# A change to a kernel

A Trainium2 kernel in raw Bass. Each change is traced through the code before it is run; then its result is given, and at the end why.

## The inputs

From the reference program:

~~~python
D_MODEL = 1024
BATCH = 1
SEQ = 1024
DEPTH = 1
DEC_BATCH = 8
DEC_SEQ = 8
PAST_LEN = 1024
PAGE_SIZE = 128
D_ATTN = D_MODEL // 2
D_SSM = D_MODEL - D_ATTN
H_A = 4
DV = D_ATTN // H_A
DQK = DV // 2
Q_BLOCK = 128
SSM_CH = 16
SSM_GROUPS = D_SSM // SSM_CH
SSM_P = 64
PEER_HEADS = 8
PEER_KEYS = 128
PEER_EXPERTS = PEER_KEYS * PEER_KEYS
PEER_TOPK = 16
PEER_DKEY = 256
PEER_DHALF = PEER_DKEY // 2
PEER_BLOCK = 128
ALPHA = (2.0 * DEPTH) ** 0.25
BETA = (8.0 * DEPTH) ** -0.25
EPS = 1e-5
MASK_VALUE = -1e30
kernel_name = "hymba_diffattn_s5_peer_step"
~~~

The reference program's inputs, by name, type and shape:

~~~text
x_prompt: float32 [1, 1024, 1024]
x_sample: float32 [8, 8, 1024]
cache_k: float32 [1, 80, 128, 4, 2, 64]
cache_v: float32 [1, 80, 128, 4, 128]
state_ssm_re: float32 [1, 8, 32, 64]
state_ssm_im: float32 [1, 8, 32, 64]
page_table: int32 [8, 8]
w_in: float32 [1, 1024, 2048]
lambda_q1: float32 [1, 64]
lambda_k1: float32 [1, 64]
lambda_q2: float32 [1, 64]
lambda_k2: float32 [1, 64]
attn_subln_g: float32 [1, 128]
ssm_lambda_re: float32 [1, 32, 64]
ssm_lambda_im: float32 [1, 32, 64]
ssm_log_dt: float32 [1, 32]
ssm_b_re: float32 [1, 32, 64, 16]
ssm_b_im: float32 [1, 32, 64, 16]
ssm_c_re: float32 [1, 32, 16, 64]
ssm_c_im: float32 [1, 32, 16, 64]
ssm_d: float32 [1, 32, 16]
ssm_w_glu: float32 [1, 512, 512]
ssm_b_glu: float32 [1, 512]
w_out: float32 [1, 1024, 1024]
ln1_g: float32 [1, 1024]
ln1_b: float32 [1, 1024]
peer_w_q: float32 [1, 1024, 2048]
peer_q_g: float32 [1, 256]
peer_sub_keys: float32 [1, 8, 2, 128, 128]
peer_u: float32 [1, 16384, 1024]
peer_v: float32 [1, 16384, 1024]
ln2_g: float32 [1, 1024]
ln2_b: float32 [1, 1024]
~~~

## The kernel

This version passes the check below. Parts that the changes do not touch are left out, as marked.

~~~python
# ... lines 1 to 3 stand in the diff
import concourse.bass as bass
from concourse import mybir
from concourse.alu_op_type import AluOpType as ALU
F32 = mybir.dt.float32
I32 = mybir.dt.int32
U32 = mybir.dt.uint32
ACT = mybir.ActivationFunctionType
X = mybir.AxisListType.X
P = 128
DM = 1024
KC = DM // P
SEQ = 1024
NT = SEQ // P
DB, DS = 8, 8
SR = DB * DS
TR = SEQ + SR
DA = 512
H = 4
DQ = 64
DV = 128
G, C, SP_ = 32, 16, 64
GP = G // 2
L = 8
NCH = SEQ // L
NC = NCH + DB
PAST = 1024
PG = 8
EH = 8
TOP = 16
NK = EH * TOP
NKEY = 128
EPS = 1e-5
ALPHA = 2.0 ** 0.25
LAM_INIT = 0.8 - 0.6 * math.exp(0.0)
SLOPE = [2.0 ** (-8.0 * (h + 1) / H) for h in range(H)]
QSCALE = [DQ ** -0.5 / s for s in SLOPE]
MASKED = -1e34
LOW = -3.0e38
WB = SEQ - P
RING = 6
# ... lines 44 to 49 left out
        self.eng, self.sem, self.n = eng, sem, 0
# ... lines 51 to 57 left out
def build(nc, a, o):
    with ExitStack() as top:
# ... lines 60 to 62 left out
        def sem(name):
            if name not in sems:
                sems[name] = top.enter_context(nc.semaphore(name))
            return sems[name]
        ident = sb("ident", [P, P])
        kT = sb("kT", [P, H, TR])
        vrows = sb("vrows", [P, NT + 1, DA])
        neglam = sb("neglam", [P, 1])
        UV = sb("UV", [P, RING, 2 * DM])
        D = sb("D", [P, RING, SR])
# ... lines 73 to 78 left out
        bias = sb("bias", [P, SEQ + DS])
        subg = sb("subg", [P, DV])
        gk = sb("gk", [P, 2])
        id2 = sb("id2", [P, SR])
        small = sb("small", [P, 64])
# ... lines 84 to 101 left out
        bg = sb("bg", [P, 4])
        lamw = sb("lamw", [P, DQ])
        lams = sb("lams", [P, 4])
        psum = top.enter_context(nc.psum_tensor("psum", [P, 8, 512], F32))
        bank = [psum[:, i, :] for i in range(8)]
        scr_q = nc.dram_tensor("scr_q", (P, H, TR), F32, kind="Internal").ap()
        scr_s = nc.dram_tensor("scr_s", (P, H, TR), F32, kind="Internal").ap()
        scr_u = nc.dram_tensor("scr_u", (G, C, L, NC), F32, kind="Internal").ap()
# ... lines 110 to 122 left out
        w_tmp = cut(uvf, 2048, KC, DM)
# ... lines 124 to 126 left out
        kst = cut(home, 6656, 4, 256)
        tAB = cut(lngf, 0, 4, 8 * NCH)
        sS = vrows[:, 2:4, :].rearrange("p t n -> p (t n)").rearrange("p (q n) -> p q n", q=4)
        gate = vrows[:, 4:6, :].rearrange("p t n -> p (t n)").rearrange("p (q n) -> p q n", q=4)
        wg = cut(lngf, 2048, 4, DA)
        CP = zx[:, :].rearrange("p (n i m c) -> p n i m c", n=2, i=GP, m=L + 1)
# ... lines 133 to 138 left out
        BB = cut(zz, 1328, 2, GP, C)
# ... lines 140 to 145 left out
        T = bigA.rearrange("p (g c) -> p g c", g=G)
        W = zy[:, 0:2 * GP * P].rearrange("p (i n c) -> p i n c", i=GP, n=2)
        HP = zy[:, :].rearrange("p (n i c) -> p n i c", n=2, i=GP)
        K0 = tAB[0:C, :, :].rearrange("c a b -> c (a b)").rearrange("c (g m d) -> c g m d", g=G, m=L)
        V = kT[:, :, :].rearrange("p h t -> p (h t)").rearrange("p (n i c) -> p n i c", n=2, i=GP)
        U = vrows[:, :, :].rearrange("p t n -> p (t n)")[:, 0:G * NC].rearrange("p (g n) -> p g n", g=G)
        tA, tB = (tAB[:, 2 * n:2 * n + 2, :].rearrange("p a b -> p (a b)") for n in range(2))
        w_out = cut(home, 0, KC, DM)
# ... lines 154 to 165 left out
        E = zy[:, 0:2 * SEQ]
        keysT = cut(zy, 2048, 2 * EH, NKEY)
        qTh = cut(zy, 4096, 2, P)
        aT = cut(zz, 0, KC, P)
        qT = cut(zz, 1024, H, P)
        oT = qT
        sT = cut(zz, 1536, 4, P)
# ... lines 173 to 178 left out
        Kst = wq[:, :, :, :].rearrange("p s k n -> p s (k n)").rearrange("p s (g n) -> p s g n", n=DA)
        Ef = E
        Om = E[:, SEQ + 16:SEQ + 16 + DA]
# ... lines 182 to 190 stand in the diff
        vs_rows = o[7].rearrange("d b t h v -> (d b t) (h v)")
        def glu_block(b):
            return (32 * b, 32) if b < 4 else (NCH, DB)
        def w_slot(i):
            slot = wq[:, i % 3, :, :] if i % 3 < 2 else UV[:, RING - 1, :].rearrange("p (k n) -> p k n", k=KC)
# ... lines 196 to 203 left out
        def sp_startup(sp):
            def w_load(i):
                if i >= 3:
                    sp.wait_ge(sem("z_ps"), W_END[i - 3])
                slot, name, _ = w_slot(i)
                sp.dma_start(slot, a["w_in"][BLOCKS[i]]).then_inc(sem(name), 16)
# ... lines 210 to 212 left out
            for half in range(2):
                k4 = slice(4 * half, 4 * half + 4)
                sp.dma_start(w_slot(0)[0][:, k4, :], a["w_in"][BLOCKS[0]][:, k4, :]).then_inc(sem(f"first{half}"), 16)
                sp.dma_start(xTc[0][:, k4, :], a["x_T"][:, 1024 * half:1024 * half + 1024].rearrange("p (k n) -> p k n", k=4))\
                  .then_inc(sem(f"first{half}"), 16)
            x_load(1)
            x_load(2)
            w_load(1)
            w_load(2)
            for n in range(12):
                q, c = divmod(n, 3)
                t0, cols = CHUNK[c]
# ... lines 225 to 241 stand in the diff
                sp.wait_ge(sem("z_ev"), Q0 + n - 12 + 1)
                sp.dma_start(scr_q[:, h, t0:t0 + cols], st[:, n % 3, 0:cols]).then_inc(sem(f"st_out{n % 3}"), 16)
# ... lines 244 to 249 stand in the diff
            for s in range(3):
                sp.wait_ge(sem(f"st_out{s}"), 128)
            sp.wait_ge(sem("ss_hs"), 1)
            sp.dma_start(qT, scr_q[:, :, 0:P]).then_inc(sem("q_in"), 16)
# ... lines 254 to 257 left out
            sp.dma_start(wg, a["ssm_w_glu"]).then_inc(sem("wg_in"), 16)
            sp.wait_ge(sem("y_out"), 256)
# ... lines 260 to 266 stand in the diff
                sp.dma_start(k_rows[t * P:t * P + P, 256 * blk:256 * blk + 256], kst[:, n, :]).then_inc(sem("k_first"), 16)
            for q in range(4):
                src = scr_y[8 * q:8 * q + 8, :, :, :].rearrange("g c j n -> (g c) j n")
                sp.dma_start(yT1[:, q, :, :], src[:, :, 32:NC]).then_inc(sem("yT1_in"), 16)
            sp.dma_start(x1[:, 0, :], a["x_all"][0:P, :]).then_inc(sem("xin"), 16)
# ... lines 272 to 278 stand in the diff
                sp.dma_start(o[4 + n].rearrange("d b (i g) p -> (d b i) (g p)", g=2), hout[0:GP, n, :])\
                  .then_inc(sem("h_out"), 16)
                sp.dma_start(o[8 + n].rearrange("d b (i g) p -> (d b i) (g p)", g=2), hout[:, 2 + n, :])\
                  .then_inc(sem("h_out"), 16)
            for n in range(4):
                blk, t = divmod(n, 2)
# ... lines 285 to 293 stand in the diff
        def pe_startup(pe):
            def ring(n):
                if n >= 4:
                    pe.wait_ge(sem("z_ev"), n - 3)
                return bank[n % 4]
            def columns(n, i, q, c):
# ... lines 300 to 312 left out
                last.then_inc(sem("z_ps"), 1)
            def rows(n, i, t):
                slot, name, value = w_slot(i)
                pe.wait_ge(sem(name), value)
                out = ring(n)
                x = x_columns(t * P, P)
                for k in range(KC):
                    last = pe.matmul(out[:, 0:256], x[:, k, :], slot[:, k, :], start=k == 0, stop=k == KC - 1)
                last.then_inc(sem("z_ps"), 1)
            def k_columns(n):
                pe.wait_ge(sem("z_ev"), K_0 + n + 1)
                if n < 2:
                    pe.wait_ge(sem("ss_y"), GP // 3 + 1)
                else:
                    pe.wait_ge(sem("k_Tcopied"), n - 1)
                for c in range(2):
                    last = pe.transpose(bank[4 + n % 2][:, c * P:c * P + P], kst[:, n, c * P:(c + 1) * P], ident[:, :])
                last.then_inc(sem("k_T"), 1)
            for n in range(12):
                columns(U0 + n, n // 6, n // 3, n % 3)
            pe.wait_ge(sem("ident"), 1)
            pe.wait_ge(sem("ss_BP"), 1)
            for r in range(8):
                if r >= 2:
                    pe.wait_ge(sem("ss_Wcopied"), r - 1)
                for q in range(4):
                    n, i = divmod(4 * r + q, GP)
# ... lines 340 to 361 stand in the diff
                for n in range(2):
                    for s in range(2):
# ... lines 364 to 393 stand in the diff
                        pe.transpose(bank[6][0:GP, m * P:(m + 1) * P], s1[:, 20 + m, :], ident[:, :])
# ... lines 395 to 405 stand in the diff
                pe.wait_ge(sem("wg_in"), 16)
                pe.wait_ge(sem("yT0_in"), 64)
            if b == 1:
                pe.wait_ge(sem("yT1_in"), 64)
# ... lines 410 to 420 stand in the diff
        def pe_unit(pe, i):
            blk, t = divmod(i, 7)
            t += 2
            r = rows_of(t)
            pe.wait_ge(sem(f"w3_in{blk % 2}"), 16 * (blk // 2 + 1))
            if i in (0, 1):
                pe.wait_ge(sem("z_ev"), G0 + 20)
                pe.wait_ge(sem("gl_mul"), 20)
            elif i < 16:
                pe.wait_ge(sem("k_Tcopied"), 4 + i - 1)
# ... lines 431 to 442 left out
        def act_startup(act):
# ... lines 444 to 455 left out
            act.activation(lams[:, 2:4], lams[:, 0:2], ACT.Exp).then_inc(sem("lam_exp"), 1)
            act.wait_ge(sem("ss_arg"), 1)
            act.activation(s1[:, 5, :], s1[:, 4, :], ACT.Exp).then_inc(sem("ss_mag"), 1)
            act.wait_ge(sem("ss_arg"), 2)
            act.activation(s1[:, 8, :], s1[:, 7, :], ACT.Sin)
            act.activation(s1[:, 9, :], s1[:, 7, :], ACT.Sin, scale=0.5).then_inc(sem("ss_sin"), 1)
            def evict(n, u, scale):
                q, c = divmod(u % 12, 3)
                cols = CHUNK[c][1]
                act.wait_ge(sem("z_ps"), n + 1)
                if u >= 3:
                    act.wait_ge(sem(f"st_out{u % 3}"), 16 * (u // 3))
                if u < 12:
                    ins = act.activation(st[:, u % 3, 0:cols].rearrange("p (j n) -> p j n", j=L),
                                         bank[n % 4][:, 0:cols].rearrange("p (n j) -> p j n", j=L), ACT.Copy)
                else:
                    ins = act.activation(st[:, u % 3, 0:cols], bank[n % 4][:, 0:cols], ACT.Copy, scale=scale)
                ins.then_inc(sem("z_ev"), 1)
            for u in range(12):
                evict(U0 + u, u, 1.0)
            for r in range(8):
                act.wait_ge(sem("ss_Wps"), r + 1)
# ... lines 478 to 493 stand in the diff
                for q in range(2):
                    last = act.activation(U[:, 6 * r:6 * r + 2 * n, :].rearrange("p (i s) c -> p i s c", s=2)[:, :, q, :],
                                          bank[(4, 6)[r % 2] + q][:, 0:n * NC].rearrange("p (i c) -> p i c", i=n),
                                          ACT.Gelu)
                last.then_inc(sem("ss_y"), 1)
# ... lines 499 to 510 stand in the diff
                act.wait_ge(sem("z_ps"), V_0 + n + 1)
                act.activation(vrows[:, t, 256 * blk:256 * blk + 256], bank[(V_0 + n) % 4][:, 0:256], ACT.Copy)\
                   .then_inc(sem("z_ev"), 1)
        def act_glu(act, b):
            nn = glu_block(b)[1]
            if b == 0:
# ... lines 517 to 526 stand in the diff
            act.wait_ge(sem("gl_mul"), 4 * b + 4)
            act.dma_start(scr_s[:, :, L * n0:L * (n0 + nn)], sS[:, :, 0:L * nn]).then_inc(sem("s_out"), 16)
        def act_unit(act, i):
            blk, t = divmod(i, 7)
# ... lines 531 to 546 left out
            act.activation(row, src, ACT.Copy).then_inc(sem("r_ev"), 1)
            act.wait_ge(sem("r_ev"), i + 1)
            act.dma_start(dst[:, 256 * (blk % 2):256 * (blk % 2) + 256], row).then_inc(sem(name), 16)
        def dve_startup(dve, step):
# ... lines 551 to 567 left out
            for n in range(2):
                step(dve.tensor_tensor_reduce(out=lamw[:, :], in0=lamv[:, 2 * n, :], in1=lamv[:, 2 * n + 1, :],
                                              scale=1.0, scalar=0.0, op0=ALU.mult, op1=ALU.add,
                                              accum_out=lams[:, n:n + 1]))
# ... lines 572 to 635 left out
            dve.sem_inc(sem("ss_CP"), 1)
# ... lines 637 to 664 left out
                last.then_inc(sem("ss_Kcopied"), 1)
            dve.wait_ge(sem("ss_Kcopied"), 4)
            dve.wait_ge(sem("ident"), 1)
# ... lines 668 to 671 left out
            dve.sem_inc(sem("ss_K0"), 1)
# ... lines 673 to 675 left out
            dve.wait_ge(sem("T_in"), 16 * L)
            dve.wait_ge(sem("ss_Vcopied"), GP)
# ... lines 678 to 707 left out
            dve.sem_inc(sem("ss_HP"), 1)
# ... lines 709 to 718 left out
            dve.sem_inc(sem("ss_hs"), 1)
            dve_constants(dve, step)
            dve.sem_inc(sem("tAB_free"), 1)
# ... lines 722 to 725 left out
            for n in range(4):
                blk, t = divmod(n, 2)
                dve.wait_ge(sem("k_T"), n + 1)
# ... lines 729 to 741 stand in the diff
            tmp = lngf[:, 0:SEQ]
            step(dve.tensor_scalar(tmp, bias[:, 0:SEQ], 0.0, MASKED, ALU.is_gt, ALU.mult))
            step(dve.tensor_tensor(bias[:, 0:SEQ], bias[:, 0:SEQ], tmp, ALU.add))
            step(dve.tensor_tensor(id2[:, :], ident[:, 0:SR], ident[:, SR:P], ALU.add))
# ... lines 746 to 756 left out
            step(dve.tensor_scalar(headm[:, :], iot[:, 0:H], hf, None, ALU.is_equal))
            step(dve.tensor_scalar(slope, headm[:, 0:1], SLOPE[0], None, ALU.mult))
            for h in range(1, H):
                step(dve.scalar_tensor_tensor(out=slope, in0=headm[:, h:h + 1], scalar=SLOPE[h], in1=slope,
                                              op0=ALU.mult, op1=ALU.add))
            step(dve.memset(sel[:, :], 0.0))
# ... lines 763 to 768 stand in the diff
                dve.wait_ge(sem("z_ev"), G0 + 4 * b + q + 1)
                if q == 0 and b:
                    dve.wait_ge(sem("s_out"), 16 * b)
                    dve.wait_ge(sem("sT_copied"), 1)
                if b == 0 and q == 0:
                    dve.wait_ge(sem("y_out"), 256)
                last = dve.tensor_tensor(sS[:, q, 0:L * nn].rearrange("p (n j) -> p j n", j=L),
                                         y_block(q, n0, nn),
                                         gate[:, q, 0:L * nn].rearrange("p (j n) -> p j n", j=L), ALU.mult)
                last.then_inc(sem("gl_mul"), 1)
            if b == 0:
                dve.wait_ge(sem("gl_mul"), 4)
                dve.tensor_copy(sT, sS[:, :, 0:P]).then_inc(sem("sT_copied"), 1)
        def dve_unit_columns(dve, i):
            blk, t = divmod(i, 7)
# ... lines 784 to 786 left out
            dve.tensor_copy(kT[:, 2 * blk:2 * blk + 2, t * P:t * P + r],
                            bank[(1, 3)[i % 2]][:, 0:256].rearrange("p (h t) -> p h t", h=2)[:, :, :r])\
               .then_inc(sem("k_Tcopied"), 1)
# ... lines 790 to 794 left out
        def wait(eng, name, value):
            if value > 0:
                eng.wait_ge(sem(name), value)
# ... lines 798 to 814 left out
        def sp_pages(sp, b, kind, half):
            for pg in range(4 * half, 4 * half + 4):
                page = sp.value_load(pages[0:1, PG * b + pg:PG * b + pg + 1], min_val=0, max_val=ku.shape[0] - 1)
                src, dst, name = (ku, Kst[:, pg // 4, pg % 4, :], f"s_K{half}") if kind == "k" else \
                    (vu, vrows[:, pg, :], "s_V")
                sp.dma_start(dst, src[bass.ds(page, 1), :, :].rearrange("g t n -> (g t) n")).then_inc(sem(name), 16)
        def sp_front(sp, t):
            wait(sp, "h_ready", 2 * t)
            rows = rows_of(t)
            sp.dma_start(qT[:, :, :rows], scr_q[:, :, t * P:t * P + rows]).then_inc(sem("q_in"), 16)
            sp.dma_start(sT[:, :, :rows], scr_s[:, :, t * P:t * P + rows]).then_inc(sem("sT_in"), 16)
            if t == NT:
                wait(sp, "pages_in", 16)
                wait(sp, "q_ps", EH * NT)
# ... lines 829 to 844 stand in the diff
        def sp_heads(sp, t):
            for e in range(EH):
                wait(sp, "q_ps", 8 * t + e - 1)
                if t == 0 and e < 2:
                    wait(sp, "z_ps", W_END[6 + e])
# ... lines 850 to 858 left out
        def sp_rest(sp):
# ... lines 860 to 869 left out
            sp.dma_start(w_out, a["w_out"][0].rearrange("(k p) n -> p k n", p=P)).then_inc(sem("w_out_in"), 16)
# ... lines 871 to 879 left out
        def pool_gather(pool, t, k):
# ... lines 881 to 886 left out
            pool.indirect_dma_start(out=UV[:, n % RING, :], out_offset=None, in_=table,
                                    in_offset=bass.IndirectOffsetOnAxis(ap=icur[:, t % 2, column(t, k):column(t, k) + 1], axis=0))\
# ... lines 889 to 897 stand in the diff
            if h == 0:
                wait(pe, "sc_ready", EH * t)
            wait(pe, "aT_ready", 4 * t + h)
# ... lines 901 to 906 left out
            last.then_inc(sem("scores"), 1)
        def pe_map_columns(pe, t, h):
            wait(pe, "map_ready", 4 * t + h + 1)
# ... lines 910 to 912 left out
            last.then_inc(sem("aT_ps"), 1)
        def pe_values(pe, t, h):
            wait(pe, "aT_ready", 4 * t + h + 1)
# ... lines 916 to 918 left out
            last.then_inc(sem("o_ready"), 1)
# ... lines 920 to 927 left out
                last.then_inc(sem("s_KTps"), 1)
# ... lines 929 to 956 left out
        def pe_sample_sum(pe, b):
            wait(pe, "s_Om", b + 1)
            pe.matmul(bank[4][0:64, :], sel[:, 56 - DS * b:120 - DS * b], Om,
                      start=b == 0, stop=b == DB - 1).then_inc(sem("s_acc"), 1)
        def pe_output(pe, t, r):
            rows = rows_of(t)
            if r == 3:
                wait(pe, "on_ready", t + 1)
                for h in range(H):
                    last = pe.transpose(bank[5][:, h * P:h * P + rows], Ef[:rows, h * P:(h + 1) * P], ident[:rows, :rows])
                last.then_inc(sem("oT_ps"), 1)
            if r in (5, 6):
                wait(pe, "oT_ready", t + 1)
                if t:
# ... lines 971 to 984 stand in the diff
                for k in range(KC):
                    last = pe.transpose(bank[2 + k // 4][:, k % 4 * P:k % 4 * P + rows], x1[:rows, t % 2, k * P:(k + 1) * P],
                                        ident[:rows, :rows])
                last.then_inc(sem("x1T_ps"), 1)
        def pe_head(pe, t, e, r):
# ... lines 990 to 1004 left out
            if r == 4:
                wait(pe, "sc_ready", n)
                wait(pe, "qT_ready", n + 1)
                wait(pe, "keys_ready", 1)
                for c in range(2):
                    last = pe.matmul(bank[0][:rows, c * NKEY:(c + 1) * NKEY], qTh[:, c, :rows], keysT[:, 2 * order(t)[e] + c, :],
# ... lines 1011 to 1023 stand in the diff
                        pe_values(pe, t, h)
            else:
                b, r = divmod(f, ST)
                if 1 <= b <= DB and r == 2:
                    pe_sample_values(pe, b - 1)
                if 1 <= b <= DB and r == 4:
# ... lines 1030 to 1042 left out
        def pe_expert(pe, t, k):
# ... lines 1044 to 1048 left out
            for e in range(2):
                for r in range(2):
                    q = 64 * (e ^ r)
                    ins = pe.matmul(bank[6 + r][q:q + 64, :], D[64 * r:64 * r + 64, n % RING, :],
# ... lines 1053 to 1055 left out
        def act_attention(act, t, h, r):
            nk = P * (t + 1)
            if r == 4:
                wait(act, "max_ready", 4 * t + h + 1)
                for c in range(2):
                    last = act.activation(Ef[:, c * nk:(c + 1) * nk], Ef[:, c * nk:(c + 1) * nk], ACT.Exp,
                                          bias=small[:, 2 + c:3 + c], accum_out=small[:, 4 + c:5 + c])
                last.then_inc(sem("exp_ready"), 1)
# ... lines 1064 to 1068 left out
                last.then_inc(sem("aT_ready"), 1)
        def act_sample(act, b, r):
# ... lines 1071 to 1077 left out
            if 1 <= b <= DB and r == 0:
                wait(act, "s_max", b)
                act.activation(Ef[:, 0:SEQ + DS], Ef[:, 0:SEQ + DS], ACT.Exp, bias=small[:, 2:3],
                               accum_out=small[:, 4:5]).then_inc(sem("s_exp"), 1)
# ... lines 1082 to 1100 left out
        def act_head(act, t, e, r):
            n = EH * t + e
            rows = rows_of(t)
            if r == 1:
# ... lines 1105 to 1108 left out
                act.activation(qh[:rows, :], bank[4][:rows, 0:2 * NKEY], ACT.Copy).then_inc(sem("q_copied"), 1)
# ... lines 1110 to 1113 left out
            if r == 5:
                wait(act, "sc_ps", n + 1)
                wait(act, "topk_done", n - 1)
                act.activation(sc[:rows, e % 2, :], bank[0][:rows, 0:2 * NKEY], ACT.Copy).then_inc(sem("sc_ready"), 1)
        def act_combine(act, t, g, r):
            rows = rows_of(t)
            p0, p1 = groups(t)[g]
            if r == 1:
                wait(act, "qs_ready", 3 * t + g + 1)
                act.activation(small[:rows, 40 + p0:40 + p1], small[:rows, 32 + p0:32 + p1], ACT.Sqrt).then_inc(sem("qr_ready"), 1)
            if r == 3:
                wait(act, "lg_ready", 3 * t + g + 1)
# ... lines 1126 to 1139 stand in the diff
            for e, r in heads_at(t, f):
                act_head(act, t, e, r)
            if t == 0 and f - 1 in GLU_AT:
                act_glu(act, 1 + GLU_AT.index(f - 1))
            if t == 0 and f - 4 in GLU_AT:
                act_glu_store(act, 1 + GLU_AT.index(f - 4))
# ... lines 1146 to 1167 left out
        def dve_attention(dve, step, t, h, r):
            nk = P * (t + 1)
            if r in (2, 3):
# ... lines 1171 to 1173 left out
                step(dve.tensor_tensor_reduce(out=Ef[:, c * nk:(c + 1) * nk], in0=S2(c, nk), in1=bias[:, SEQ - nk:SEQ],
                                              scale=SLOPE[h], scalar=LOW, op0=ALU.add, op1=ALU.max,
                                              accum_out=small[:, c:c + 1]))
                if c:
                    dve.tensor_scalar(small[:, 2:4], small[:, 0:2], -1.0, None, ALU.mult).then_inc(sem("max_ready"), 1)
# ... lines 1179 to 1185 left out
                                         op0=ALU.mult, op1=ALU.add).then_inc(sem("map_ready"), 1)
# ... lines 1187 to 1236 left out
        def dve_output(dve, step, t, r):
# ... lines 1238 to 1268 left out
            if r in (10, 11, 12):
                ins = layer_norm(dve, step, x, rows, 0, bn, mv, 16, "var_ready", "sd_ready", t + 1, r - 10)
# ... lines 1271 to 1294 left out
        def dve_combine(dve, step, t, g, r):
# ... lines 1296 to 1300 left out
            scale = small[:rows, 40 + p0:40 + p1]
# ... lines 1302 to 1329 left out
            if r == 4:
                step(dve.scalar_tensor_tensor(out=key[:rows, cols], in0=key[:rows, cols], scalar=float(NKEY), in1=pf[:rows, cols],
                                              op0=ALU.mult, op1=ALU.add))
# ... lines 1333 to 1335 left out
                step(dve.reciprocal(top, top))
                step(dve.tensor_tensor(gates, gates, wide(top), ALU.mult))
# ... lines 1338 to 1349 stand in the diff
                dve_sample(dve, step, *divmod(f, ST))
            dve_output(dve, step, t, f - base(t))
            for e, r in heads_at(t, f):
                dve_head(dve, step, t, e, r)
            if t == 0 and f - 3 in GLU_AT:
# ... lines 1355 to 1364 left out
        def dve_sum(dve, step, t):
# ... lines 1366 to 1369 left out
            for e in range(2):
                for d, r in halves:
                    q = 64 * (e ^ r)
                    out = x[64 * d:64 * d + 64, 512 * e:512 * e + 512]
                    scale = ALPHA if t < NT or r == 0 else 1.0
                    step(dve.scalar_tensor_tensor(out=out, in0=out, scalar=scale, in1=bank[6 + r][q:q + 64, :],
                                                  op0=ALU.mult, op1=ALU.add))
            dve.sem_inc(sem("sum_read"), 1)
        def dve_finish(dve, step, t, part):
            ins = layer_norm(dve, step, x1[:, t % 2, :], rows_of(t), 2, bn2, mv2, 18, "var2_ready", "sd2_ready", t + 1, part)
            if part == 2:
                ins.then_inc(sem("y_ready"), 1)
# ... lines 1382 to 1388 stand in the diff
            return [(e, f - heads_from(t, e)) for e in range(EH) if 0 <= f - heads_from(t, e) < 10]
        def combine_at(t, g):
# ... lines 1391 to 1394 left out
        def fronts(t, k):
            own = [(t, lead(t) + k)]
# ... lines 1397 to 1403 stand in the diff
            return next((i for i in range(28) if t == 0 and unit_at(i) + later == k), None)
        with nc.Block() as block:
# ... lines 1406 to 1423 left out
            def _(pool):
                pool.memset(ident[:, :], 0.0).then_inc(sem("id0"), 1)
                pool.wait_ge(sem("id0"), 1)
                pool.affine_select(out=ident[:, :], in_=ident[:, :], compare_op=ALU.not_equal, fill=1.0,
                                   base=0, pattern=[[-1, P]], channel_multiplier=1).then_inc(sem("ident"), 1)
# ... lines 1429 to 1433 left out
                pool.memset(T, 0.0).then_inc(sem("T_zero"), 1)
# ... lines 1435 to 1525 left out
    arrays, ins = {}, {}
    for n in _INS:
        arrays[f"in_{n}"] = data[n]
        ins[n] = nc.dram_tensor(f"in_{n}", data[n].shape, _mybir.dt.from_np(data[n].dtype), kind="ExternalInput").ap()
# ... lines 1530 to 1534 left out
~~~

## The check

Each version is built for the chip and then run in the instruction-level simulator with its race detector on. The run must end, and the outputs must be finite and agree with the reference within bounds. A version can fail by a data race, a semaphore race, a deadlock, NaN or inf, wrong values, a read of memory that it has not written, or a refusal by the build. The simulator fills memory that was never written with NaN and refuses most reads of bytes that still belong to an earlier tile.

## Change 1, to the kernel above

~~~diff
--- before.py
+++ after.py
@@ -1,3 +1,4 @@
+import itertools
 import math
 from contextlib import ExitStack
 import numpy as np
@@ -182,9 +183,10 @@
         BLOCKS = [6, 7, 0, 1, 2, 3, 4, 5]
         U0, Q0, K_0, V_0, G0 = 0, 12, 24, 28, 32
         W_END = [6, 12, 18, 24, 26, 28, 30, 32]
-        GLU_BANKS = ((1, 3, 6, 7), (6, 7, 6, 7)) + 3 * ((1, 2, 3, 1),)
         def glu_bank(n):
-            return GLU_BANKS[n // 4][n % 4]
+            return ((3, 5) if n < 4 else (1, 3))[n % 4 // 2]
+        def glu_out(n):
+            return bank[glu_bank(n)][:, 256 * (n % 2):256 * (n % 2) + 256]
         k_rows = o[2].rearrange("d b t h c q -> (d b t) (h c q)")
         v_rows = o[3].rearrange("d b t h v -> (d b t) (h v)")
         ks_rows = o[6].rearrange("d b t h c q -> (d b t) (h c q)")
@@ -225,17 +227,18 @@
                 sp.wait_ge(sem("z_ev"), U0 + n + 1)
                 sp.dma_start(scr_u[8 * q:8 * q + 8, :, :, t0 // L:(t0 + cols) // L].rearrange("g c j n -> (g c) j n"),
                              st[:, n % 3, 0:cols].rearrange("p (j n) -> p j n", j=L)).then_inc(sem(f"st_out{n % 3}"), 16)
+                if c == 2:
+                    for s in range(3):
+                        sp.wait_ge(sem(f"st_out{s}"), 16 * q + 16)
+                    for j in range(L):
+                        sp.dma_start(U[C * (L - 1 - j):C * (L - j), 8 * q:8 * q + 8, :],
+                                     scr_u[8 * q:8 * q + 8, :, j, :].rearrange("g c n -> c g n")).then_inc(sem("U_in"), 16)
             w_load(3)
-            for s in range(3):
-                sp.wait_ge(sem(f"st_out{s}"), 64)
-            for j in range(4):
-                U_load(sp, j)
             w_load(4)
             sp.wait_ge(sem("ss_K0"), 1)
             sp.wait_ge(sem("T_zero"), 1)
-            for j in range(L):
-                sp.dma_start(T[C * (L - 1 - j):C * (L - j), :, C * j:P],
-                             K0[:, :, 0:L - j, :].rearrange("c g m d -> c g (m d)")).then_inc(sem("T_in"), 16)
+            for j in range(0, L, 2):
+                T_load(sp, j)
             for n in range(12, 24):
                 h, c = divmod(n - 12, 3)
                 t0, cols = CHUNK[c]
@@ -244,6 +247,7 @@
                 if n == 18:
                     w_load(5)
             w_load(6)
+            w_load(7)
             sp.wait_ge(sem("ss_y"), 3)
             for j in range(L):
                 y_store(sp, j, 0)
@@ -260,7 +264,6 @@
             for q in range(4):
                 src = scr_y[8 * q:8 * q + 8, :, :, :].rearrange("g c j n -> (g c) j n")
                 sp.dma_start(yT0[:, q, :, :], src[:, :, 0:32]).then_inc(sem("yT0_in"), 16)
-            w_load(7)
             for n in range(4):
                 blk, t = divmod(n, 2)
                 sp.wait_ge(sem("z_ev"), K_0 + n + 1)
@@ -272,7 +275,10 @@
             sp.wait_ge(sem("tAB_free"), 1)
             for n, name in enumerate(("ln1_g", "ln1_b")):
                 sp.dma_start(lng[:, n, :], a[name][0, :].partition_broadcast(P)).then_inc(sem("ln1_in"), 16)
-            sp.dma_start(w_tmp, a["w_out"][0].rearrange("(k p) n -> p k n", p=P)).then_inc(sem("w_tmp_in"), 16)
+            for half in (1, 0):
+                sp.dma_start(w_tmp[:, 4 * half:4 * half + 4, :],
+                             a["w_out"][0, 512 * half:512 * half + 512, :].rearrange("(k p) n -> p k n", p=P))\
+                  .then_inc(sem(f"w_tmp_in{half}"), 16)
             sp.dma_start(keysT, a["peer_keys"]).then_inc(sem("keys_in"), 16)
             sp.wait_ge(sem("ss_hout"), 1)
             for n in range(2):
@@ -285,9 +291,9 @@
                 sp.wait_ge(sem("z_ev"), V_0 + n + 1)
                 sp.dma_start(v_rows[t * P:t * P + P, 256 * blk:256 * blk + 256], vrows[:, t, 256 * blk:256 * blk + 256])\
                   .then_inc(sem("v_out"), 16)
-        def U_load(eng, j):
-            eng.dma_start(U[C * (L - 1 - j):C * (L - j), :, :], scr_u[:, :, j, :].rearrange("g c n -> c g n"))\
-               .then_inc(sem("U_in"), 16)
+        def T_load(eng, j):
+            eng.dma_start(T[C * (L - 1 - j):C * (L - j), :, C * j:P],
+                          K0[:, :, 0:L - j, :].rearrange("c g m d -> c g (m d)")).then_inc(sem("T_in"), 16)
         def y_store(eng, j, half):
             gs = slice(0, 18) if half == 0 else slice(18, G)
             eng.dma_start(scr_y[gs, :, j, :].rearrange("g c n -> c g n"), U[C * j:C * j + C, gs, :]).then_inc(sem("y_out"), 16)
@@ -340,22 +346,20 @@
                     last = pe.transpose(bank[4 + r % 2][:, q * P:(q + 1) * P],
                                         BP[:, n, i, :, :].rearrange("p j c -> p (j c)"), ident[:, :])
                 last.then_inc(sem("ss_Wps"), 1)
-            pe.wait_ge(sem("ss_CP"), 1)
-            for r in range(4):
+            def k_round(r):
                 if r == 1:
-                    pe.wait_ge(sem("ss_Wcopied"), 8)
+                    pe.wait_ge(sem("ss_Vcopied"), GP)
                 if r >= 2:
                     pe.wait_ge(sem("ss_Kcopied"), r - 1)
-                for g in range(8 * r, 8 * r + 8):
-                    i, s = g // 2, g % 2 * 64
-                    for n in range(2):
-                        last = pe.matmul(bank[(6, 4)[r % 2] + g % 2][0:C, i % 4 * P:(i % 4 + 1) * P],
-                                         BB[s:s + 64, n, i, :],
-                                         CP[s:s + 64, n, i, 0:L, :].rearrange("p m c -> p (m c)"),
-                                         start=n == 0, stop=n == 1)
+                for i, n, b in itertools.product(range(4 * r, 4 * r + 4), range(2), range(2)):
+                    s = 64 * b
+                    last = pe.matmul(bank[(6, 4)[r % 2] + b][0:C, i % 4 * P:(i % 4 + 1) * P], BB[s:s + 64, n, i, :],
+                                     CP[s:s + 64, n, i, 0:L, :].rearrange("p m c -> p (m c)"), start=n == 0, stop=n == 1)
                 last.then_inc(sem("ss_Kps"), 1)
-            pe.wait_ge(sem("U_in"), 16 * L)
-            pe.wait_ge(sem("ss_Kcopied"), 4)
+            pe.wait_ge(sem("ss_CP"), 1)
+            k_round(0)
+            pe.wait_ge(sem("U_in"), 64 * L)
+            pe.wait_ge(sem("ss_Wcopied"), 8)
             for i in range(GP):
                 if i >= 2:
                     pe.wait_ge(sem("ss_Vcopied"), i - 1)
@@ -364,30 +368,33 @@
                         last = pe.matmul(bank[4 + i % 2][64 * s:64 * s + 64, n * NC:(n + 1) * NC],
                                          W[:, i, n, 64 * s:64 * s + 64], U[:, 2 * i + s, :], start=True, stop=True)
                 last.then_inc(sem("ss_Vps"), 1)
+            for r in range(1, 4):
+                k_round(r)
             for n in range(12):
                 columns(Q0 + n, 2 + n // 6, n // 3, n % 3)
+            for n in range(4):
+                rows(K_0 + n, 4 + n // 2, n % 2)
             pe.wait_ge(sem("T_in"), 16 * L)
+            pe.wait_ge(sem("ss_Kcopied"), 4)
             pe.wait_ge(sem("ss_HP"), 1)
-            for g in range(G):
-                i, s = g // 2, g % 2 * 64
+            for i in range(GP):
                 r, q = divmod(i, 3)
-                if q == 0 and s == 0:
+                if q == 0:
                     pe.wait_ge(sem("ss_Vcopied"), GP)
                     if r >= 2:
                         pe.wait_ge(sem("ss_y"), r - 1)
-                out = bank[(4, 6)[r % 2] + g % 2][:, q * NC:(q + 1) * NC]
-                pe.matmul(out, T[:, g, :], U[:, g, :], start=True, stop=False)
-                for n in range(2):
-                    last = pe.matmul(out, CP[s:s + 64, n, i, 1:L + 1, :].rearrange("p m c -> p (m c)"),
+                out = [bank[(4, 6)[r % 2] + b][:, q * NC:(q + 1) * NC] for b in range(2)]
+                for b in range(2):
+                    pe.matmul(out[b], T[:, 2 * i + b, :], U[:, 2 * i + b, :], start=True, stop=False)
+                for n, b in itertools.product(range(2), range(2)):
+                    s = 64 * b
+                    last = pe.matmul(out[b], CP[s:s + 64, n, i, 1:L + 1, :].rearrange("p m c -> p (m c)"),
                                      HP[s:s + 64, n, i, :], start=False, stop=n == 1)
-                if s and (q == 2 or g == G - 1):
+                if q == 2 or i == GP - 1:
                     last.then_inc(sem("ss_yps"), 1)
             for n in range(4):
-                blk, t = divmod(n, 2)
-                rows(K_0 + n, 4 + blk, t)
-                if n:
-                    k_columns(n - 1)
-                else:
+                rows(V_0 + n, 6 + n // 2, n % 2)
+                if n == 0:
                     pe.wait_ge(sem("ss_hs"), 1)
                     pe.wait_ge(sem("ss_y"), GP // 3 + 1)
                     for m in range(2):
@@ -395,11 +402,7 @@
                     for m in range(2):
                         last = pe.transpose(bank[7][:, m * P:(m + 1) * P], tB[:, m * P:(m + 1) * P], ident[:, :])
                     last.then_inc(sem("ss_hps"), 1)
-            for n in range(4):
-                blk, t = divmod(n, 2)
-                rows(V_0 + n, 6 + blk, t)
-                if n == 0:
-                    k_columns(3)
+                k_columns(n)
         def pe_glu(pe, b):
             if b == 0:
                 pe.wait_ge(sem("ss_hout"), 1)
@@ -410,11 +413,11 @@
             n0, nn = glu_block(b)
             for q in range(4):
                 n = G0 + 4 * b + q
-                used = [m for m in range(4 * b + q) if glu_bank(m) == glu_bank(4 * b + q)]
+                used = [m for m in range(4 * b) if glu_bank(m) == glu_bank(4 * b + q)]
                 if used:
                     pe.wait_ge(sem("z_ev"), G0 + used[-1] + 1)
                 for k in range(4):
-                    last = pe.matmul(bank[glu_bank(4 * b + q)][:, 0:L * nn], wg[:, k, q * P:(q + 1) * P],
+                    last = pe.matmul(glu_out(4 * b + q)[:, 0:L * nn], wg[:, k, q * P:(q + 1) * P],
                                      y_block(k, n0, nn),
                                      start=k == 0, stop=k == 3)
                 last.then_inc(sem("z_ps"), 1)
@@ -478,16 +481,22 @@
                 n, i = divmod(4 * r, GP)
                 act.activation(W[:, i:i + 4, n, :], bank[4 + r % 2][:, :].rearrange("p (q c) -> p q c", q=4), ACT.Copy)\
                    .then_inc(sem("ss_Wcopied"), 1)
-            for s in range(3):
-                act.wait_ge(sem(f"st_out{s}"), 64)
-            for j in range(4, L):
-                U_load(act, j)
             for i in range(GP):
                 act.wait_ge(sem("ss_Vps"), i + 1)
                 act.activation(V[:, :, i, :], bank[4 + i % 2][:, 0:2 * NC].rearrange("p (n c) -> p n c", n=2),
                                ACT.Copy).then_inc(sem("ss_Vcopied"), 1)
+            act.wait_ge(sem("ss_K0"), 1)
+            act.wait_ge(sem("T_zero"), 1)
+            for j in range(1, L, 2):
+                T_load(act, j)
             for u in range(12, 24):
                 evict(Q0 + u - 12, u, QSCALE[(u - 12) // 3])
+            for n in range(4):
+                act.wait_ge(sem("z_ps"), K_0 + n + 1)
+                if n == 0:
+                    for s in range(3):
+                        act.wait_ge(sem(f"st_out{s}"), 128)
+                act.activation(kst[:, n, :], bank[(K_0 + n) % 4][:, 0:256], ACT.Copy).then_inc(sem("z_ev"), 1)
             for r in range(GP // 3 + 1):
                 act.wait_ge(sem("ss_yps"), r + 1)
                 n = min(3, GP - 3 * r)
@@ -499,12 +508,6 @@
             act.wait_ge(sem("ss_y"), GP // 3 + 1)
             for j in range(4, L):
                 y_store(act, j, 1)
-            for n in range(4):
-                act.wait_ge(sem("z_ps"), K_0 + n + 1)
-                if n == 0:
-                    for s in range(3):
-                        act.wait_ge(sem(f"st_out{s}"), 128)
-                act.activation(kst[:, n, :], bank[(K_0 + n) % 4][:, 0:256], ACT.Copy).then_inc(sem("z_ev"), 1)
             act.wait_ge(sem("y_out"), 256)
             for n in range(4):
                 blk, t = divmod(n, 2)
@@ -517,10 +520,10 @@
                 act.wait_ge(sem("bg_in"), 16)
             for q in range(4):
                 n = 4 * b + q
-                act.wait_ge(sem("z_ps"), G0 + n + 1)
+                act.wait_ge(sem("z_ps"), G0 + n - n % 2 + 2)
                 if b:
                     act.wait_ge(sem("gl_mul"), n - 3)
-                act.activation(gate[:, q, 0:L * nn], bank[glu_bank(n)][:, 0:L * nn], ACT.Sigmoid, bias=bg[:, q:q + 1])\
+                act.activation(gate[:, q, 0:L * nn], glu_out(n)[:, 0:L * nn], ACT.Sigmoid, bias=bg[:, q:q + 1])\
                    .then_inc(sem("z_ev"), 1)
         def act_glu_store(act, b):
             n0, nn = glu_block(b)
@@ -729,13 +732,6 @@
                 dve.tensor_copy(kT[:, 2 * blk:2 * blk + 2, t * P:t * P + P],
                                 bank[4 + n % 2][:, 0:256].rearrange("p (h t) -> p h t", h=2))\
                    .then_inc(sem("k_Tcopied"), 1)
-            dve.wait_ge(sem("keys_in"), 16)
-            for c in range(2):
-                ins = dve.tensor_scalar(keysT.rearrange("p (e c) n -> p c e n", c=2)[:, c, :, :],
-                                        keysT.rearrange("p (e c) n -> p c e n", c=2)[:, c, :, :],
-                                        gk[:, c:c + 1], None, ALU.mult)
-            step(ins)
-            dve.sem_inc(sem("keys_ready"), 1)
             dve.wait_ge(sem("h_out"), 64)
         def dve_constants(dve, step):
             dve.wait_ge(sem("gain_in"), 32)
@@ -763,6 +759,72 @@
             step(dve.tensor_scalar(spare, spare, 64.0, None, ALU.mult))
             step(dve.tensor_tensor(spare, spare, q, ALU.add))
             step(dve.tensor_scalar(sel[:, 56:56 + DS], iot[:, 0:DS], spare, None, ALU.is_equal))
+        def dve_keys(dve, step):
+            dve.wait_ge(sem("keys_in"), 16)
+            for c in range(2):
+                ins = dve.tensor_scalar(keysT.rearrange("p (e c) n -> p c e n", c=2)[:, c, :, :],
+                                        keysT.rearrange("p (e c) n -> p c e n", c=2)[:, c, :, :],
+                                        gk[:, c:c + 1], None, ALU.mult)
+            step(ins)
+            dve.sem_inc(sem("keys_ready"), 1)
+        def first_scores(h):
+            return bank[h // 2][:, 256 * (h % 2):256 * (h % 2) + 256]
+        def first_sums(h, n, m):
+            o_ = (0, 24, 32, 40)[h] + n
+            return small[:, o_:o_ + m]
+        def first_map(h, c):
+            return Ef[:, 256 * h + P * c:256 * h + P * c + P]
+        def pe_first(pe):
+            pe.wait_ge(sem("q_in"), 16)
+            pe.wait_ge(sem("z_ev"), G0)
+            pe.wait_ge(sem("k_Tcopied"), 4)
+            for h in range(H):
+                for c in range(2):
+                    last = pe.matmul(first_scores(h)[:, P * c:P * c + P], qT[64 * c:64 * c + 64, h, :],
+                                     kT[64 * c:64 * c + 64, h, 0:P], start=True, stop=True)
+                last.then_inc(sem("scores"), 1)
+            pe_glu(pe, 0)
+            for h in range(H):
+                pe.wait_ge(sem("map_ready"), h + 1)
+                last = pe.transpose(bank[2][:, h * P:(h + 1) * P], first_map(h, 1), ident[:, :])
+            last.then_inc(sem("aT_ps"), 4)
+            pe.wait_ge(sem("aT_ready"), 4)
+            for h in range(H):
+                last = pe.matmul(bank[4][:, h * DV:(h + 1) * DV], aT[:, h, :], vrows[:, 0, h * DV:(h + 1) * DV],
+                                 start=True, stop=True)
+            last.then_inc(sem("o_ready"), 4)
+            pe.wait_ge(sem("sT_copied"), 1)
+            pe.wait_ge(sem("w_tmp_in1"), 16)
+            for e in range(2):
+                for k in range(4, KC):
+                    pe.matmul(bank[e], sT[:, k - 4, :], w_tmp[:, k, 512 * e:512 * e + 512], start=k == 4, stop=False)
+        def act_first(act):
+            for h in range(H):
+                act.wait_ge(sem("max_ready"), h + 1)
+                for c in range(2):
+                    last = act.activation(first_map(h, c), first_map(h, c), ACT.Exp, bias=first_sums(h, 2 + c, 1),
+                                          accum_out=first_sums(h, 4 + c, 1))
+                last.then_inc(sem("exp_ready"), 1)
+            act_glu(act, 0)
+            act.wait_ge(sem("aT_ps"), 4)
+            act.activation(aT[:, 0:H, :].rearrange("p k t -> p (k t)"), bank[2], ACT.Copy).then_inc(sem("aT_ready"), 4)
+            act_glu_store(act, 0)
+        def dve_first(dve, step):
+            for h in range(H):
+                dve.wait_ge(sem("scores"), 2 * (h // 2) + 2)
+                for c in range(2):
+                    step(dve.tensor_tensor_reduce(out=first_map(h, c), in0=first_scores(h)[:, P * c:P * c + P],
+                                                  in1=bias[:, SEQ - P:SEQ], scale=SLOPE[h], scalar=LOW, op0=ALU.add,
+                                                  op1=ALU.max, accum_out=first_sums(h, c, 1)))
+                dve.tensor_scalar(first_sums(h, 2, 2), first_sums(h, 0, 2), -1.0, None, ALU.mult).then_inc(sem("max_ready"), 1)
+            for h in range(H):
+                dve.wait_ge(sem("exp_ready"), h + 1)
+                step(dve.reciprocal(first_sums(h, 6, 2), first_sums(h, 4, 2)))
+                step(dve.tensor_scalar(first_sums(h, 7, 1), first_sums(h, 7, 1), neglam[:, 0:1], None, ALU.mult))
+                step(dve.tensor_scalar(first_map(h, 0), first_map(h, 0), first_sums(h, 6, 1), None, ALU.mult))
+                dve.scalar_tensor_tensor(out=first_map(h, 1), in0=first_map(h, 1), scalar=first_sums(h, 7, 1),
+                                         in1=first_map(h, 0), op0=ALU.mult, op1=ALU.add).then_inc(sem("map_ready"), 1)
+            dve_glu(dve, 0)
         def dve_glu(dve, b):
             n0, nn = glu_block(b)
             for q in range(4):
@@ -829,16 +891,21 @@
                 sp_pages(sp, 0, "k", 0)
                 sp_pages(sp, 0, "k", 1)
                 for b in range(DB):
+                    if 0 < b < DB - 1:
+                        wait(sp, "s_KTps", 8 * b + 4)
+                        sp_pages(sp, b + 1, "k", 0)
                     wait(sp, "s_O", b)
                     sp_pages(sp, b, "v", 0)
                     sp_pages(sp, b, "v", 1)
                     if b == 0:
                         wait(sp, "topk_done", EH * NT)
                     sp.dma_start(vnew, vrows[DS * b:DS * b + DS, NT, :]).then_inc(sem("vnew_in"), 16)
+                    if b == 0:
+                        wait(sp, "s_KTps", 4)
+                        sp_pages(sp, 1, "k", 0)
                     if b < DB - 1:
-                        for half in range(2):
-                            wait(sp, "s_KTps", 8 * b + 4 * half + 4)
-                            sp_pages(sp, b + 1, "k", half)
+                        wait(sp, "s_KTps", 8 * b + 8)
+                        sp_pages(sp, b + 1, "k", 1)
                 wait(sp, "s_KTps", 8 * DB)
             wait(sp, "y_out3", 16 * (t - 1))
             sp.dma_start(x1[:, t % 2, :], a["x_all"][t * P:(t + 1) * P, :]).then_inc(sem("xin"), 16)
@@ -889,9 +956,6 @@
                 .then_inc(sem(f"uv_in{n % RING}"), 16)
         def pe_scores(pe, t, h):
             wait(pe, "q_in", 16 * t + 16)
-            if t == 0 and h == 0:
-                wait(pe, "z_ev", G0)
-                wait(pe, "k_Tcopied", 4)
             if t == 2 and h == 0:
                 wait(pe, "k_Tcopied", 2 * (NT + 1))
                 wait(pe, "r_ev", 28)
@@ -971,14 +1035,13 @@
                     wait(pe, "sT_in", 16 * t)
                     wait(pe, "w_out_in", 16)
                 else:
-                    wait(pe, "sT_copied", 1)
-                    wait(pe, "w_tmp_in", 16)
+                    wait(pe, "w_tmp_in0", 16)
                 e = r - 5
                 wo = w_out if t else w_tmp
-                for k in range(KC):
+                for k in range(KC if t else 4):
                     cols = (oT if k < 4 else sT)[:, k % 4, :rows]
                     last = pe.matmul(bank[e][:rows, :], cols, wo[:, k, 512 * e:512 * e + 512],
-                                     start=k == 0, stop=k == KC - 1)
+                                     start=t > 0 and k == 0, stop=k == (KC if t else 4) - 1)
                 last.then_inc(sem("h_ready"), 1)
             if r == 13:
                 wait(pe, "x1_ready", t + 1)
@@ -1011,13 +1074,14 @@
                                      start=True, stop=True)
                 last.then_inc(sem("sc_ps"), 1)
         def pe_front(pe, t, f):
-            if t < NT:
+            if t == 0:
+                if f == 0:
+                    pe_first(pe)
+            elif t < NT:
                 h, r = divmod(f, AT)
                 if h < H:
                     if r == 0:
                         pe_scores(pe, t, h)
-                        if t == 0 and h == 0:
-                            pe_glu(pe, 0)
                     if r == 8:
                         pe_map_columns(pe, t, h)
                     if r == 10:
@@ -1126,14 +1190,13 @@
                 act.activation(gcur[:rows, t % 2, TOP * p0:TOP * p1].rearrange("p (e k) -> p e k", k=TOP), best[:rows, p0:p1, :],
                                ACT.Exp).then_inc(sem("ex_ready"), 1)
         def act_front(act, t, f):
-            if t < NT:
+            if t == 0:
+                if f == 0:
+                    act_first(act)
+            elif t < NT:
                 h, r = divmod(f, AT)
                 if h < H:
                     act_attention(act, t, h, r)
-                    if t == 0 and f == 5:
-                        act_glu(act, 0)
-                    if t == 0 and f == 9:
-                        act_glu_store(act, 0)
             else:
                 act_sample(act, *divmod(f, ST))
             act_output(act, t, f - base(t))
@@ -1338,12 +1401,15 @@
                 step(dve.tensor_copy(icur[:rows, t % 2, cols], key[:rows, cols]))
                 dve.sem_inc(sem("cur_ready"), 1)
         def dve_front(dve, step, t, f):
-            if t < NT:
+            if t == 0:
+                if f == 0:
+                    dve_first(dve, step)
+                if f == base(0) + 5:
+                    dve_keys(dve, step)
+            elif t < NT:
                 h, r = divmod(f, AT)
                 if h < H:
                     dve_attention(dve, step, t, h, r)
-                    if t == 0 and f == 8:
-                        dve_glu(dve, 0)
             else:
                 if f == 0:
                     dve_sample_setup(dve, step)
@@ -1382,7 +1448,7 @@
         AT = 12
         ST = 6
         def base(t):
-            return 4 * AT if t < NT else ST * DB + 6
+            return (4 * AT if t else 0) if t < NT else ST * DB + 6
         def heads_from(t, e):
             return base(t) + 15 + (5 if t < NT else 4) * e + (4 if t == 0 and e else 0)
         def heads_at(t, f):
@@ -1397,7 +1463,7 @@
             if t == 0:
                 own = [(0, lead(0) + 2 * k), (0, lead(0) + 2 * k + 1)] if k < TWICE else [(0, lead(0) + TWICE + k)]
             return own + [(t + 1, k - NK + lead(t + 1))] if t < NT and k >= NK - lead(t + 1) else own
-        GLU_AT = [base(0) + 7, base(0) + 20, base(0) + 28, base(0) + 33]
+        GLU_AT = [base(0) + 20, base(0) + 28, base(0) + 33, base(0) + 38]
         def unit_at(i):
             return 14 + 5 * i // 2
         def unit_at_step(t, k, later):
~~~

### Trace

1. Hunks in order.
- `itertools` import.
- `glu_bank` now (3,5) for b=0, else (1,3); `glu_out` packs two q per bank.
- `sp_startup`: U loads move into the u loop, 8 per q, all on `U_in`; T loads split between SP (even j) and ACT (odd j); `w_load(7)` earlier; `w_tmp` in two halves.
- `pe_startup`: `k_round(0)`, V matmuls, `k_round(1..3)`, Q columns, K rows, y loop, V rows with `k_columns`.
- `pe_glu`, `act_glu`: new `used`, new `z_ps` wait.
- `act_startup`: `kst` eviction moved before the Gelu loop.
- New `dve_keys`, `pe_first`, `act_first`, `dve_first`: banks 0, 1, 2, 4, `small`, `Ef`, `aT`.
- `sp_front`: page loads reordered.
- `pe_output` at t=0 continues an open accumulation; `base(0)` = 0; `GLU_AT` shifted.

2. U loads. After q, each `st_out{s}` has q+1 DMAs, so `16 * q + 16` is the full count: 16 at q=0, 64 at q=3. 32 DMAs give 512 = `64 * L`. Do the loads overwrite `vrows` while in use? `U` was written at the same stage before, and `vrows` V rows come after `y_out` 256. Counts agree.

3. Startup banks 4 to 7. `k_round(0)` writes banks 6, 7; the W transposes use 4, 5. The V loop writes 4, 5 after `ss_Wcopied` 8. `k_round(1)` writes 4, 5 after `ss_Vcopied` GP; r=2 waits `ss_Kcopied` 1 for banks 6, 7; r=3 waits 2. In the new order i, n, b each bank sees start then stop for one i before the next i starts, so a `start` clears only bits of finished groups. b=0 (rows 0:64) and b=1 (rows 64:128) go to different banks. The y loop does the same with `out[b]`, and waits `ss_Kcopied` 4. `ss_yps` rises at i = 2, 5, 8, 11, 14, 15: six, equal to `GP // 3 + 1`.

4. Cycles in startup? DVE waits `ss_Kcopied` 4, raises `ss_K0`, then waits `T_in` and `ss_Vcopied`. PE reaches `k_round(1)` after ACT's V copies, which need only `ss_Vps`. ACT waits `ss_K0` after those copies; PE's k rounds need nothing later from ACT. Q columns wait `z_ev` from ACT, which resumes after `ss_K0`. `w_load(6)` waits `z_ps` 24, `w_load(7)` waits `W_END[4]` = 26 (K rows 0, 1), now before the y loop; SP's later `ss_y` wait is therefore reachable. `w_load(5)` at n=18 precedes K row 2. ACT's `st_out` 128 needs SP's q stores, issued before `ss_y`. No cycle is found.

5. V rows. `rows(28)` uses `ring`: wait `z_ev` 25, bank 0. ACT evicts V after `y_out` 256, whose stores depend on `ss_y`. `k_columns(0)` writes bank 4 after `ss_y` 6; the state transposes use 6, 7. `k_columns(2)` waits `k_Tcopied` 1, after DVE's `ss_hs` and constants. This closes.

6. GLU packing. b=0: n=0,1 in bank 3, n=2,3 in bank 5, 256 columns each (`L * nn` = 256). ACT waits `G0 + n - n % 2 + 2`: n=0 and 1 wait G0+2, n=2 and 3 wait G0+4, so both groups of a bank are complete before the read. Bank 3's last use, V row 31, is covered by `z_ev` G0; bank 5's, `k_columns(3)`, by `k_Tcopied` 4. b=1, q=0 targets bank 1 with `used` empty; earlier users of bank 1 are ordered by lines left out.

7. Score matmuls in `pe_first`. For h=0: c=0 has `qT[0:64, 0, :]` as stationary and `kT[0:64, 0, 0:P]` as moving, output `bank[0][:, 0:128]`. c=1 has `qT[64:128, 0, :]` and `kT[64:128, ...]`, output `bank[0][:, 128:256]`. h=1 continues in bank 0 at columns 256:384 (c=0) and 384:512 (c=1); h=2, 3 repeat this in bank 1. K is 64, so c=0 sits in the row tile at partition 0 and c=1 in the row tile at partition 64. Both outputs span all 128 PSUM partitions of one bank.

8. Does anything separate c=0 from c=1? The loop holds only `pe.matmul`, and `last.then_inc(sem("scores"), 1)` follows c=1; no `pe.wait_ge` stands between them or between h=0 and h=1. The Trainium skill, "TensorE: Matmul & The Clock Gate", states that matmuls on different row groups run concurrently, starting a few nanoseconds apart, so program order does not keep them apart. The Trainium skill, "PSUM — Partial Sum Buffer", states that different row tiles may not access one bank at the same time, that software must synchronise them, and that such writes into one bank and quadrant raise the collision error from 4 fp32 columns upward; these have 128. Every other printed 64-row matmul pair gives each row tile its own bank: `bank[(6, 4)[r % 2] + b]`, `out[b]`, `bank[6 + r]` in `pe_expert`. This pair is a PSUM bank conflict on every schedule.

9. Remaining `pe_first` accesses. `dve_first` waits `scores` `2 * (h // 2) + 2`: 2 for h=0,1, 4 for h=2,3, so DVE reads a bank only after its writes end. Transposes into bank 2 follow `map_ready`; ACT reads after `aT_ps` 4. Bank 4 values follow `aT_ready` 4. The `w_tmp` matmuls into banks 0, 1 follow `map_ready` 4, after DVE's score reads. They start at k=4 and stay open; `pe_output` r=5,6 adds k=0..3 without `start`; the r=3 transposes touch bank 5 only. All counters end at 4, matching `4 * t + h` for t=1.

10. `small` columns. h=0: 0..7, h=1: 24..31, h=2: 32..39, h=3: 40..47. Each is written by `accum_out` before its read. Columns 32..47 are reused by the combine stage later. Other users of 24..31 are in lines left out. `Ef` spans 0..1023, inside `zy[:, 0:2048]`, clear of `keysT` at 2048.

11. `dve_keys` runs at f=5, and `pe_head` r=4 needs it at f=19. `sp_front` at t=NT: K half 0 of b+1 waits `s_KTps` 8b+4, half 1 waits 8b+8, as before; for b=0 half 0 is issued in the separate branch, for b=7 none. Each half is loaded once per b.

12. Weighing. Counts and waits in startup close. The first fault is step 8: two row tiles writing bank 0 back to back with no wait, certain on every schedule, reached right after startup. The reuse of bank 1 by GLU block 1 and of `small` 24..31 rests on omitted lines and comes later. The forecast is a PSUM bank conflict reported as a data race.

Verdict before the run: it fails with a data race (chance of passing: 17 in 100).

### Result

The version failed with a data race.

~~~text
PsumBankConflict: PSUM bank conflict (core 0): PE WRITE(psum) and the earlier PE WRITE(psum) both use PSUM bank 0, partitions 0-31, and nothing orders them: the earlier instruction is PE instruction #525 and engine PE is only synchronized with PE instructions through #524. PSUM collision: two Tensor Engine matmuls from different row tiles (stationary operands at SBUF partitions 0 and 64, tiling mode 64x128) write the same PSUM bank quadrant (partitions 0-127 and 0-127) without ordering. The PE array runs different row tiles of one tiling mode concurrently; on trn2 this is NRT error 1004 (PSUM_COLLISION) at 4 or more fp32 columns per matmul and silently wrong sums at 1-2 columns.
Prior Instruction I-8431 :  PE Matmult wait:S[k_Tcopied]>=4 out=[dt.float32@psum_set:[[4096, 128], [1, 128]]] in=[dt.float32@kT_set:[[4352, 64], [1, 128]], dt.float32@zone_z_set+1024:[[3280, 64], [1, 128]]] start_tensor_calc=True stop_tensor_calc=True tile_size=(64, 128) tile_position=(0, 0) 
Current Instruction I-8432 :  PE Matmult out=[dt.float32@psum_set+128:[[4096, 128], [1, 128]]] in=[dt.float32@kT_set+278528:[[4352, 64], [1, 128]], dt.float32@zone_z_set+210944:[[3280, 64], [1, 128]]] start_tensor_calc=True stop_tensor_calc=True tile_size=(64, 128) tile_position=(64, 0)  update:S[scores]++1
~~~

## Trying a fix

Step 8 found this. The message's I-8431 (tile position 0) and I-8432 (tile position 64) are h=0, c=0 and c=1, both in bank 0; `first_scores` picks the bank by head. Choosing it by `c` gives each row tile one bank, but makes DVE wait for all heads.

~~~diff
--- before.py
+++ after.py
@@ -768,6 +768,6 @@
             step(ins)
             dve.sem_inc(sem("keys_ready"), 1)
-        def first_scores(h):
-            return bank[h // 2][:, 256 * (h % 2):256 * (h % 2) + 256]
+        def first_scores(h, c):
+            return bank[c][:, P * h:P * h + P]
         def first_sums(h, n, m):
             o_ = (0, 24, 32, 40)[h] + n
@@ -781,5 +781,5 @@
             for h in range(H):
                 for c in range(2):
-                    last = pe.matmul(first_scores(h)[:, P * c:P * c + P], qT[64 * c:64 * c + 64, h, :],
+                    last = pe.matmul(first_scores(h, c), qT[64 * c:64 * c + 64, h, :],
                                      kT[64 * c:64 * c + 64, h, 0:P], start=True, stop=True)
                 last.then_inc(sem("scores"), 1)
@@ -812,7 +812,7 @@
         def dve_first(dve, step):
             for h in range(H):
-                dve.wait_ge(sem("scores"), 2 * (h // 2) + 2)
+                dve.wait_ge(sem("scores"), H)
                 for c in range(2):
-                    step(dve.tensor_tensor_reduce(out=first_map(h, c), in0=first_scores(h)[:, P * c:P * c + P],
+                    step(dve.tensor_tensor_reduce(out=first_map(h, c), in0=first_scores(h, c),
                                                   in1=bias[:, SEQ - P:SEQ], scale=SLOPE[h], scalar=LOW, op0=ALU.add,
                                                   op1=ALU.max, accum_out=first_sums(h, c, 1)))
~~~

Bank 0 now takes only row tile 0 and bank 1 only row tile 64; four heads of 128 columns fill each bank's 512. Every group is one matmul, so a later `start` harms none. DVE waits for `scores` 4, which PE raises without needing DVE's first maps, so neither a read collision nor a cycle arises. The risk is a fault hidden so far in `small` 24 to 31, the open accumulation or the moved GLU steps. Chance of passing: 74 in 100.

The patched version passed the check.

The run confirms the bank-by-`c` split, in the simulator only; the patched version was not run on a chip. The patch cures the fault and leaves the rest of the change in place. It gives up an overlap: `dve_first` could read heads 0 and 1 at `scores` 2, while PE wrote heads 2 and 3, and now waits for 4. The risks that the forecast named did not show.

## Why change 1 failed

The deciding rule is that of the Trainium skill, "PSUM — Partial Sum Buffer": different row tiles of one tiling mode must not write one bank and quadrant unsynchronised, and disjoint columns do not help. On a chip such writes, 128 fp32 columns wide, would raise `PSUM_COLLISION` (status 1004), so the harm is real (not run on a chip). Before the change these scores came from `pe_scores`, where a bank for each `c` likely protected them; its matmul lines are left out.

The trace in hindsight. One printed step is false in a detail: step 10 says each `small` column is written by `accum_out`, but only offsets 0, 1, 4 and 5 of a head's eight are; offsets 2 and 3 come from `dve.tensor_scalar`, and 6 and 7 from `dve.reciprocal`. Each is still written before its read, so the verdict is unaffected. Steps 7 and 8 decided the case, and both hold. Steps 4, 5 and 11 leaned partly on left-out lines (`columns`, `w_slot`, the `s_KTps` increments, and for step 5 four of the 16 stores that `y_out` 256 counts, since the printed `y_store` loops issue only twelve); steps 6 and 10 said so for bank 1 in GLU block 1 and for `small` 24..31. The patched version leaves the GLU lines and those `small` columns unchanged and passes, so both doubts are settled for the simulator check only. The trace named no second fault.

To carry over. When new matmuls take operands from different SBUF start partitions (here 0 and 64, 64 rows each), work out the PSUM bank of each output. Row tiles of one tiling mode whose outputs share a 32-partition quadrant need separate banks, a semaphore wait or an explicit drain, even at disjoint columns.
